# A change to a kernel

A Trainium2 kernel in raw Bass. Each change is traced through the code before it is run; then its result is given, and at the end why.

## The inputs

From the reference program:

~~~python
D_MODEL = 1024
BATCH = 1
SEQ = 512
DEPTH = 2
GRID_W = 64
CTX_LEN = 256
BRANCH_W = D_MODEL // 2
N_BRANCH = 3
M_HEADS = 4
M_DV = BRANCH_W // M_HEADS
M_DQK = M_DV // 2
M_CHUNK = 128
M_INIT = -1e30
POOL_GROUPS = 4
POOL_GC = BRANCH_W // POOL_GROUPS
POOL_WINDOWS = (2, 4, 8, 16)
NA_HEADS = 8
NA_DH = BRANCH_W // NA_HEADS
NA_KH = 8
NA_KW = 16
N_EXPERTS = 16
EXPERT_FF = D_MODEL
EC_FACTOR = 2
ROPE_BASE = 10000.0
RMS_EPS = 1e-6
N_MOD = 6
SPLIT_SIZES = (M_HEADS * M_DQK, M_HEADS * M_DQK, M_HEADS * M_DV, M_HEADS * M_DV, 4 * M_HEADS,
               POOL_GROUPS * POOL_GC, NA_HEADS * NA_DH, NA_HEADS * NA_DH, NA_HEADS * NA_DH,
               N_BRANCH * D_MODEL)
PROJ_W = sum(SPLIT_SIZES)
kernel_name = 'hybrid_mlstm_pool_natten_ecmoe_dit'
_drawn_inputs = setup_inputs
def setup_inputs(seed: int = 0) -> dict:
    key = jax.random.key(seed)
    ks = jax.random.split(key, 20)
    f32 = jnp.float32
    def nrm(k, shape, scale):
        return jax.random.normal(k, shape, f32) * scale
    D = D_MODEL
    lin = jnp.linspace(3.0, 6.0, M_HEADS, dtype=f32)
    gb_base = jnp.zeros((4, M_HEADS), f32).at[1].set(lin).at[3].set(lin)
    return {
        'x': nrm(ks[0], (BATCH, SEQ, D), 1.0),
        'c': nrm(ks[1], (BATCH, D), 1.0),
        'ctx': nrm(ks[2], (BATCH, CTX_LEN, D), 1.0),
        'c_ctx': nrm(ks[3], (D,), 1.0),
        'norm_gain': 1.0 + nrm(ks[4], (DEPTH, 4, D), 0.05),
        'ada_w': nrm(ks[5], (DEPTH, D, N_MOD * D), 0.5 * D ** -0.5),
        'ada_b': nrm(ks[6], (DEPTH, N_MOD * D), 0.02),
        'w_in': nrm(ks[7], (DEPTH, D, PROJ_W), D ** -0.5),
        'mlstm_gate_bias': gb_base[None] + nrm(ks[8], (DEPTH, 4, M_HEADS), 0.1),
        'pool_w': nrm(ks[9], (DEPTH, POOL_GROUPS, POOL_GC, POOL_GC), POOL_GC ** -0.5),
        'pool_scale': 1.0 + nrm(ks[10], (DEPTH, BRANCH_W), 0.1),
        'na_rpb': nrm(ks[11], (DEPTH, NA_HEADS, 2 * NA_KH - 1, 2 * NA_KW - 1), 0.1),
        'w_branch': nrm(ks[12], (DEPTH, N_BRANCH, BRANCH_W, D), BRANCH_W ** -0.5),
        'w_out': nrm(ks[13], (DEPTH, D, D), D ** -0.5),
        'router_w': nrm(ks[14], (DEPTH, D, N_EXPERTS), D ** -0.5),
        'w_gate': nrm(ks[15], (DEPTH, N_EXPERTS, D, EXPERT_FF), D ** -0.5),
        'w_up': nrm(ks[16], (DEPTH, N_EXPERTS, D, EXPERT_FF), D ** -0.5),
        'w_down': nrm(ks[17], (DEPTH, N_EXPERTS, EXPERT_FF, D), EXPERT_FF ** -0.5),
    }
def setup_inputs(seed=0):
    import zlib
    import numpy as np
    out = dict(_drawn_inputs(seed))
    spreads = {}
    factors = {'na_rpb': 3.789}
    for name, (base, spread) in spreads.items():
        noise = np.random.default_rng([zlib.crc32(name.encode()), seed]).standard_normal(out[name].shape)
        drawn = base * np.exp(spread * noise) if base else spread * noise
        out[name] = __import__('jax').numpy.asarray(drawn.astype(out[name].dtype))
    for name, factor in factors.items():
        out[name] = (out[name] * factor).astype(out[name].dtype)
    return out
~~~

## The kernel

This version passes the check below. Parts that the changes do not touch are left out, as marked.

~~~python
import concourse.bass as bass
from concourse import mybir
from contextlib import ExitStack
F32 = mybir.dt.float32
F32R = mybir.dt.float32r
U32 = mybir.dt.uint32
ALU = mybir.AluOpType
ACT = mybir.ActivationFunctionType
AX = mybir.AxisListType
D, S, CTX, DEPTH = 1024, 512, 256, 2
TOK = S + CTX
P = 128
KD = D // P
LT, CT = S // P, CTX // P
NT = LT + CT
BW = D // 2
KB = BW // P
MH, DV, DK = 4, 128, 64
NH, DH = 8, 64
GW, ROWS = 64, 8
NB, QC, KC = 4, 16, 32
# ... lines 22 to 31 left out
CW = 1360
# ... lines 33 to 64 left out
def build(nc, A, out):
    ctx = ExitStack()
    with ctx:
        def sb(name, width, dt=F32, parts=P):
            return ctx.enter_context(nc.sbuf_tensor(name, [parts, width], dt))
        made = {}
        def sem(name):
            if name not in made:
                made[name] = ctx.enter_context(nc.semaphore(name))
            return made[name]
# ... lines 75 to 78 left out
        x_raw = sb("x_sb", NT * D)[:, :]
        x_sb = x_raw.rearrange("p (t d) -> p t d", t=NT)
# ... lines 81 to 84 left out
        zone = sb("zone", ZW)
        def rounded(name, width, at_):
            return nc.alloc_sbuf_tensor_at(name, [P, width], F32R, offset=at_)[:, :]
        hi_r = rounded("hi_r", NT * D, zone_at).rearrange("p (k t) -> p k t", k=KD)
        lo_r = rounded("lo_r", NT * D, x_at).rearrange("p (k t) -> p k t", k=KD)
# ... lines 90 to 95 left out
        cst = sb("cst", CW)
# ... lines 97 to 100 left out
        def cut(area, off, pattern=None, width=None, parts=P, **k):
            ap = area[0:parts, off:off + width]
            return ap.rearrange(pattern, **k) if pattern else ap
# ... lines 104 to 121 left out
        mask_d = [cst[:, CMF:CMF + P], cst[:, CMB:CMB + P]]
        at = [0]
        def sm(width, pattern=None, **k):
            o = at[0]
            at[0] += width
            assert at[0] <= 3440
            return cut(small, o, pattern, width, **k)
        NP_ROWS = 100
        stage = [sm(P) for _ in range(DEPTH)]
        pcol = [sm(NP_ROWS) for _ in range(DEPTH)]
# ... lines 132 to 139 stand in the diff
        gbias = sm(16)
        gates = sm(NT * 16)
        def g64(n):
            return [sm(64, "p (r c) -> p r c", r=2) for _ in range(n)]
        lf, ga, gt1, mprev, mlast, amax, ucol, xp2 = g64(8)
        xpa = sm(192, "p (x r c) -> p x r c", x=3, r=2)
        xp0, xp1, xp3 = xpa[:, 0], xpa[:, 1], xpa[:, 2]
        dec2 = sm(24, "p (r c g) -> p r c g", r=2, c=NT)
        amx = sm(1)
        rden, dn = sm(4), sm(4)
        mx8 = sm(8)
        nmx = sm(4)
        mxA, mxS = [sm(16, "p (k s) -> p k s", k=KD) for _ in range(2)]
        rsum = sm(4)
# ... lines 154 to 160 stand in the diff
        qk_tm = cut(zone, 9216, "p (c n) -> p c n", 3072, c=NT)
        hsum = cut(zone, 12288, "p (c n) -> p c n", 3072, c=NT)
        o = Z0
# ... lines 164 to 236 left out
        PS = [ctx.enter_context(nc.psum_tensor(f"ps{i}", [P, 1024], F32)) for i in range(4)]
        def bank(j):
            return PS[j // 2][:, (j % 2) * 512:(j % 2) * 512 + 512]
        v_dram = [dram(f"v_dram{l}", (S, BW)) for l in range(DEPTH)]
        xn_dram = [dram(f"xn_dram{l}", (TOK, D)) for l in range(DEPTH)]
        x_dram = [dram(f"x_dram{l}", (S, D)) for l in range(DEPTH)]
        moe_dram = [dram("moe_dram0", (TOK, D))]
        mod_dram = dram("mod_dram", (2, D, 2))
        g_dram = [dram(f"g_dram{l}", (D, 2)) for l in range(DEPTH)]
        u_dram = [dram(f"u_dram{l}", (64, P)) for l in range(DEPTH)]
        units, filled = {}, [0] * 6
        def add(key, src, slot, pat, **k):
            filled[slot] += 1
            units[key] = (src, slot, filled[slot], pat, k)
# ... lines 251 to 257 stand in the diff
        ADA_STEP = {0: 4, 1: 5, 2: 6, 4: 7, 5: 8, 7: 9, 8: 10, 10: 11}
        O_BANKS = (6, 7, 0, 1, 2, 3)
        KN_ORDER = ((3, 0, 1, 2), (1, 3, 0, 2))
        moe_base = []
        for l in range(DEPTH):
            def nxt(key, src, slot):
                add((l,) + key, src, slot, None)
            def half_cols(name, half):
                c = dict(qk=C_QK, v=C_V, o=C_O, kn=C_KN, qn=C_QN, vn=C_VN, pu=C_PU)[name]
# ... lines 267 to 280 left out
        SPLITS = [(name, half) for name in ("qk", "v", "o", "kn", "qn", "vn", "pu") for half in HALVES.get(name, (0, 1))] \
# ... lines 282 to 294 left out
        def n1_dve(l, what, n):
            return 18 * l + {"rstd": n + n // 2 + 1, "xn": n + n // 2 + 2, "scale": 10, "low": 11 + n}[what]
# ... lines 297 to 310 left out
        def near_rows(l):
            return l > 0
        SETS = [[(0, 0, 64, 2, 0), (1, 64, 32, 4, 512)], [(0, 0, 64, 2, 0)]]
# ... lines 314 to 335 left out
        def _(pe):
            mm, tr = nc.tensor.matmul, nc.tensor.transpose
            def unit(key):
                src, slot, count, _, _ = units[key]
                pe.wait_ge(w_ready(slot), 16 * count)
# ... lines 341 to 343 left out
            def split_unit(l, *key):
                pe.wait_ge(sem("w_lo"), l * NSP + SPLITS.index(key) + 1)
# ... lines 346 to 365 left out
            def ada_columns(l, g, b):
# ... lines 367 to 369 left out
                i.then_inc(sem("ada_T"), 1)
            pe.wait_ge(sem("const_in"), 16)
            pe.wait_ge(sem("ones_set"), 1)
            for l in range(DEPTH):
                ph = NPH * l
                first = l == 0
                if first:
                    pe.wait_ge(sem("stage_in"), 80 * DEPTH)
# ... lines 378 to 381 left out
                def early_columns():
                    for t in range(NT):
                        if t % 2:
                            pe.wait_ge(sem("n1_dve"), n1_dve(l, "xn", t))
                        else:
                            pe.wait_ge(sem("n1_xn"), l * 3 + t // 2 + 1)
                        for k in range(3):
                            i = tr(PS[k][:, t * P:(t + 1) * P], xn[:, t, k * P:(k + 1) * P], ident)
                            if t == NT - 1:
                                i.then_inc(sem("n1_T"), 1)
# ... lines 392 to 395 left out
                ada_columns(l, 0, 7)
                if not first:
# ... lines 398 to 407 stand in the diff
                def to_columns(tag, tiles):
                    for k in range(KD):
                        if k == 0:
                            pe.wait_ge(sem(f"{tag}_xn"), l * NT + tiles)
                        if k >= 4:
                            pe.wait_ge(sem(f"{tag}_colL"), l * KD + k - 3)
                            if tiles > LT:
                                pe.wait_ge(sem(f"{tag}_colC"), l * KD + k - 3)
                        for t in range(tiles):
                            i = tr(PS[k % 4][:, t * P:(t + 1) * P], xn[:, t, k * P:(k + 1) * P], ident)
# ... lines 418 to 463 left out
                for u, name in enumerate(("qk", "v")):
                    banks = (QK_BANKS, V_BANKS)[u]
                    for half in range(2):
                        w = split_unit(l, name, half)
                        for t in range(NT):
                            if u and half == 0 and t:
# ... lines 470 to 478 stand in the diff
                            for k in range(4):
                                i = rows3(bank(banks[t]), 4 * half + k, k, t, w, half == 0 and k == 0, half == 1 and k == 3)
# ... lines 481 to 484 left out
                            if slot == 6:
                                select_gates()
                            if slot == 9:
# ... lines 488 to 670 left out
                for t in range(NT):
                    if t in (2, 3):
                        pe.wait_ge(sem("ada_read"), 3 * l + t)
# ... lines 674 to 742 left out
                def gain_rows(which, b):
                    for s in range(2):
# ... lines 745 to 747 left out
                        i.then_inc(sem(f"grow{which}"), 1)
# ... lines 749 to 804 left out
                def in_half(s, gi):
                    w = slot_ap(s).rearrange("p (k n) -> p k n", k=4)
                    _, c0, M, G, _ = SETS[l][gi]
# ... lines 808 to 813 left out
                def out_half(s, gi):
                    w = slot_ap(s).rearrange("p (k n) -> p k n", k=4)
                    _, _, M, G, _ = SETS[l][gi]
# ... lines 817 to 886 left out
        def _(act):
            A_ = nc.scalar.activation
            n_link = [0]
            def link(ins):
                n_link[0] += 1
                ins.then_inc(sem("act_link"), 1)
                act.wait_ge(sem("act_link"), n_link[0])
            def split(l, h):
                _, slot, count, _, _ = units[(l,) + SPLITS[h]]
                act.wait_ge(w_ready(slot), 16 * count)
                A_(unit_hi(slot, ring_r), unit_lo(slot), ACT.Copy).then_inc(sem("w_hi"), 1)
# ... lines 898 to 903 stand in the diff
                def root(tag, tiles):
                    A_(ssx[:, 0:tiles], ssx[:, 0:tiles], ACT.Sqrt, bias=epsc, scale=1.0 / D).then_inc(sem(f"{tag}_ss"), 1)
                if first:
                    act.wait_ge(sem("pcol"), 1)
                    A_(csil[:, :, 0:2], pcol[0][:, 0:16].rearrange("p (s k) -> p k s", s=2), ACT.Silu)\
                        .then_inc(sem("csil"), 1)
                def row_root(t):
                    link(A_(junk, x_sb[:, t, :], ACT.Square, accum_out=ssx[:, t:t + 1]))
                    A_(ssx[:, t:t + 1], ssx[:, t:t + 1], ACT.Sqrt, bias=epsc, scale=1.0 / D).then_inc(sem("n1_ss"), 1)
                def row_scaled(t):
                    act.wait_ge(sem("n1_dve"), n1_dve(l, "rstd", t))
                    A_(xn[:, t, :], x_sb[:, t, :], ACT.Copy, scale=rstd[:, t:t + 1]).then_inc(sem("n1_xn"), 1)
                if first:
                    act.wait_ge(sem("x_in"), 32)
# ... lines 918 to 923 left out
                else:
                    for t in range(NT + 1):
                        if t < NT:
                            act.wait_ge(sem(f"moe_in{t}"), 16)
                            link(A_(junk, xn[:, t, :], ACT.Square, accum_out=ss[:, t:t + 1]))
                            A_(ss[:, t:t + 1], ss[:, t:t + 1], ACT.Sqrt, bias=epsc, scale=1.0 / D).then_inc(sem("n3_ss"), 1)
# ... lines 930 to 937 left out
                def norm_cols(tag, tiles, dst, which):
                    if tag == "n2":
                        act.wait_ge(sem("n2_rstd"), l + 1)
                        for t in range(0, tiles, 2):
                            A_(xn[:, t, :], x_sb[:, t, :], ACT.Copy, scale=rstd[:, t:t + 1]).then_inc(sem("n2_xn"), 1)
                    else:
# ... lines 944 to 956 stand in the diff
                def u_load(u):
                    r, c = outs[u]
                    st = (FW, BWD)[r].index(c)
                    src = u_dram[l][32 * r + 4 * st:32 * r + 4 * st + 4, :].rearrange("(o h) t -> o (h t)", o=1)
                    act.dma_start(U[u % 3], src.to_broadcast([P, 512])).then_inc(sem(f"U_in{u % 3}"), 16)
                outs = scan_outputs(l)
                for t in range(NT):
                    act.wait_ge(sem("proj"), l * PER["proj"] + t + 1)
                    A_(qk_tm[:, t, 0:256], bank(QK_BANKS[t])[:, 0:256], ACT.Copy, scale=DK ** -0.5)
                    A_(qk_tm[:, t, 256:512], bank(QK_BANKS[t])[:, 256:512], ACT.Copy).then_inc(sem("proj_out"), 1)
                    if t == 0:
                        act.wait_ge(sem("gate_dve"), gate_dve(l, "fabs"))
                        link(A_(gt1[:, :, 0:24], gt1[:, :, 0:24], ACT.Exp, scale=-1.0))
                        A_(gt1[:, :, 0:24], gt1[:, :, 0:24], ACT.Ln, bias=1.0).then_inc(sem("softp"), 1)
# ... lines 971 to 980 left out
                def turned(j):
# ... lines 982 to 985 left out
                    A_(kT[:, :, c * P:(c + 1) * P], b4[:, 2:4, :], ACT.Copy).then_inc(sem("qkT"), 1)
                def decays(u):
# ... lines 988 to 990 left out
                    for h in range(MH):
                        i = A_(U[u % 3][:, h * P:(h + 1) * P], U[u % 3][:, h * P:(h + 1) * P], ACT.Exp,
                               bias=ga[:, r, 4 * st + h:4 * st + h + 1])
# ... lines 994 to 1015 left out
                for n in range(12):
                    r, c = n % 2, (FW, BWD)[n % 2][n // 2]
                    if c < nt(l):
# ... lines 1019 to 1025 left out
                        for h in range(MH):
                            x0 = 129 * (h // 2)
                            i = A_(qcs[u % 2][:, h, :], bank(2 + h % 2)[:, x0:x0 + 129], ACT.Copy,
                                   scale=xp0[:, r, 4 * (n // 2) + h:4 * (n // 2) + h + 1])
# ... lines 1030 to 1044 left out
                A_(hss[:, 0:4 * nt(l)], hss[:, 0:4 * nt(l)], ACT.Sqrt, bias=epsc, scale=1.0 / DV).then_inc(sem("hroot"), 1)
# ... lines 1046 to 1063 left out
                for f in KN_ORDER[l]:
                    act.wait_ge(sem("np"), l * PER["np"] + g + 1)
                    A_(knT[:, f, :], PS[f][:, 0:TOK], ACT.Copy).then_inc(sem("np_out"), 1)
# ... lines 1067 to 1090 left out
                def rows_B(grp):
# ... lines 1092 to 1094 left out
                    A_(rowB[grp % 2], bank(6 + grp % 2)[:, 256:512], ACT.Copy).then_inc(sem("a_B"), 1)
# ... lines 1096 to 1098 left out
                for t in range(NT):
# ... lines 1100 to 1102 left out
                    A_(vstage[t % 2] if t < LT else vctx[:, t - LT, :], bank(VN_BANKS[t]), ACT.Copy).then_inc(sem("np_out"), 1)
# ... lines 1104 to 1106 left out
                for n in range(len(steps)):
# ... lines 1108 to 1113 left out
                    A_(prT[n % 2][0][:, lo:512], bank(4)[:, lo:512], ACT.Copy).then_inc(sem("a_pT0"), 1)
# ... lines 1115 to 1130 left out
                def branch_hi(b, k):
                    A_(br_hi(b)[:, k, 0:TW(l)], brT[:, b, k, 0:TW(l)], ACT.Copy).then_inc(sem("br_hi"), 1)
                def split_branch(q):
                    act.wait_ge(sem(f"mg_in{q % 2}"), 16 * (6 * l + q // 2 + 1))
                    A_(branch_w(q, True, ring_r), branch_w(q, False), ACT.Copy).then_inc(sem("w_hi"), 1)
# ... lines 1136 to 1138 left out
                for n in range(3 * KD):
# ... lines 1140 to 1148 left out
                    A_(sg[f % 2][:, 0:TW(l)], PS[(f % 2) * 2 + 1][:, 0:TW(l)], ACT.Sigmoid).then_inc(sem("mg_sg"), 1)
                    if bi < 2 and 1 <= f <= KB:
                        branch_hi(bi + 1, f - 1)
                    if n in (19, 21):
                        act.wait_ge(sem("x_back"), l * PER["x_back"] + 32)
                        A_(wo_hi(0, n // 21), wo_lo(0, n // 21, False), ACT.Copy).then_inc(sem("br_hi"), 1)
                def wout_hi(h):
                    act.wait_ge(w_ready(1), 16 * units[l, "wout", 1][2])
                    A_(wo_hi(1, h), wo_lo(1, h, False), ACT.Copy).then_inc(sem("br_hi"), 1)
                wout_hi(0)
                phase_end(act, ph + 1)
                def put_rows(which, b):
                    for s in range(2):
                        act.wait_ge(sem(f"grow{which}"), 2 * l + s + 1)
                        i = A_(grow[:, s, :], PS[b + s][:, :], ACT.Copy)
                    i.then_inc(sem(f"growS{which}"), 1)
                for t in range(nt(l)):
                    A_(hi_r[:, :, t * P:(t + 1) * P], acc[:, :, t * P:(t + 1) * P], ACT.Copy).then_inc(sem("h_hi"), 1)
                    if t == 1:
                        wout_hi(1)
                for t in range(nt(l) + 1):
                    if t < nt(l):
                        act.wait_ge(sem("y"), l * PER["y"] + t + 1)
                        link(A_(yjunk, PS[2 + t % 2][:, :], ACT.Square, accum_out=ss[:, t:t + 1]))
                        A_(ss[:, t:t + 1], ss[:, t:t + 1], ACT.Sqrt, bias=epsc, scale=1.0 / D).then_inc(sem("yss"), 1)
# ... lines 1174 to 1180 left out
                A_(part[:, 0:TW(l)], PS[1][:, 0:TW(l)], ACT.Copy).then_inc(sem("part"), 1)
# ... lines 1182 to 1187 left out
                with act.Fori(0, NE) as e:
# ... lines 1189 to 1199 left out
                    A_(hidL.rearrange("p b g m -> p (b g m)"), bank(6), ACT.Copy).then_inc(sem("hidL"), 1)
# ... lines 1201 to 1209 left out
                if not first:
                    for t in range(LT):
                        act.wait_ge(sem("oh_add"), 4 * NE + t + 3)
                        link(A_(junk, xn[:, t, :], ACT.Square, accum_out=ss[:, t:t + 1]))
                        A_(ss[:, t:t + 1], ss[:, t:t + 1], ACT.Sqrt, bias=epsc, scale=1.0 / D).then_inc(sem("n3_ss"), 1)
        @block.vector
        def _(dve):
            V = nc.vector
            n_link = [0]
            def link(ins):
                n_link[0] += 1
                ins.then_inc(sem("dve_link"), 1)
                dve.wait_ge(sem("dve_link"), n_link[0])
            def ada_cols(l, g, b):
                dve.wait_ge(sem("ada_T"), 3 * l + g + 1)
                src = bank(b).rearrange("p (u q m) -> p u q m", u=4, q=4)[:, :, :, 0:2]
                V.tensor_tensor(modc[l][:, 16 * g:16 * g + 16, :].rearrange("p (u q) s -> p u q s", u=4), src,
                                pcol[l][:, 48 + 16 * g:64 + 16 * g].rearrange("p (u q) -> p u q", u=4)
                                .unsqueeze(3).to_broadcast([P, 4, 4, 2]), ALU.add).then_inc(sem("ada_read"), 1)
# ... lines 1229 to 1237 stand in the diff
                                     gcol[:, 2 * i + 1, :].unsqueeze(2).to_broadcast([P, 8, 2]), ALU.mult))
            def add_experts(l, t):
                dve.wait_ge(sem("n3_ss"), l * PER["n3_ss"] + t + 1)
                link(V.reciprocal(rstd[:, t:t + 1], ss[:, t:t + 1]))
                link(V.scalar_tensor_tensor(xn[:, t, :], xn[:, t, :], rstd[:, t:t + 1], grow[:, t // LT, :],
                                            ALU.mult, ALU.mult))
                V.tensor_tensor(x_sb[:, t, :], x_sb[:, t, :], xn[:, t, :], ALU.add).then_inc(sem("x_tile"), 1)
# ... lines 1245 to 1252 left out
            dve.wait_ge(sem("const_in"), 16)
            for l in range(DEPTH):
                ph = NPH * l
                first = l == 0
                if first:
# ... lines 1258 to 1263 stand in the diff
                    V.reciprocal(rstd[:, t:t + 1], ssx[:, t:t + 1]).then_inc(sem("n1_dve"), 1)
                    dve.wait_ge(sem("n1_dve"), n1_dve(l, "rstd", t))
                    if t % 2:
                        V.tensor_scalar(xn[:, t, :], x_sb[:, t, :], rstd[:, t:t + 1], None, ALU.mult).then_inc(sem("n1_dve"), 1)
# ... lines 1268 to 1270 left out
                else:
                    dve.wait_ge(sem("growS1"), l)
                    for t in range(NT):
                        add_experts(l - 1, t)
                        if t:
# ... lines 1276 to 1282 stand in the diff
                        dve.wait_ge(sem("n2_ss"), l + 1)
                        link(V.reciprocal(rstd[:, 0:tiles], ssx[:, 0:tiles]))
                        dve.sem_inc(sem("n2_rstd"), 1)
                        for t in range(1, tiles, 2):
                            V.tensor_scalar(xn[:, t, :], x_sb[:, t, :], rstd[:, t:t + 1], None, ALU.mult)\
                                .then_inc(sem("n2_xn"), 1)
# ... lines 1289 to 1305 stand in the diff
                V.memset(mprev[:, :, 0:4], NEG)
                dve.wait_ge(sem("gate_pe"), gate_pe(l, "gsel"))
                dve.wait_ge(sem("gw_in"), 48 * (l + 1))
                b7 = bank(7)
                g4 = gates.rearrange("p (r c x) -> p r c x", r=2, c=NT)
                link(V.tensor_tensor(g4, b7[:, 0:96].rearrange("p (r c x) -> p r c x", r=2, c=NT),
                                     gbias.rearrange("p (r x) -> p r x", r=2).unsqueeze(2).to_broadcast([P, 2, NT, 8]), ALU.add))
# ... lines 1313 to 1321 left out
                V.tensor_tensor(lf[:, :, 0:24], lf[:, :, 0:24], gt1[:, :, 0:24], ALU.subtract).then_inc(sem("gate_dve"), 1)
# ... lines 1323 to 1351 left out
                for t in range(LT):
                    dve.wait_ge(sem("proj_out"), l * PER["proj_out"] + t + 1)
                    qk = qk_tm[:, t, :].rearrange("p (h d) -> p h d", d=DK)
# ... lines 1355 to 1365 left out
                    V.tensor_tensor(qk_tm[:, t, :], t_rope[0], t_rope[1], ALU.add).then_inc(sem("rope"), 1)
# ... lines 1367 to 1431 left out
                def fin(grp):
                    kind, hg, b, _ = steps[grp * 2]
                    dve.wait_ge(sem("a_B"), l * PER["a_B"] + grp + 1)
                    src, mul = bank(6 + grp % 2)[:, 0:256], rowB[grp % 2]
                    if kind == "L":
                        dst = brT[:, 2, 2 * hg:2 * hg + 2, 0:S].rearrange("p f (r b q) -> p f r b q", r=ROWS, b=NB)[:, :, :, b, ::-1]
                        src, mul = [x.rearrange("p (f r q) -> p f r q", f=2, r=ROWS) for x in (src, mul)]
                    else:
                        dst = brT[:, 2, 2 * hg:2 * hg + 2, S + b * P:S + (b + 1) * P]
                        src, mul = [x.rearrange("p (f q) -> p f q", f=2) for x in (src, mul)]
                    V.tensor_tensor(dst, src, mul, ALU.mult).then_inc(sem("a_fin"), 1)
# ... lines 1443 to 1488 left out
                for n, gi in enumerate(POOL_ORDER):
                    w = WINDOWS[gi]
                    dve.wait_ge(sem("pu"), l * PER["pu"] + n + 1)
                    src, dst, step = pu, pA, 1
                    while step < w:
                        link(V.tensor_tensor(dst[:, gi, 0:PADW + 1 - 2 * step], src[:, gi, 0:PADW + 1 - 2 * step],
                                             src[:, gi, step:PADW + 1 - step], ALU.add))
                        src, dst, step = dst, (pB, pA)[dst is pB], 2 * step
# ... lines 1497 to 1513 left out
                for n in range(3 * KD):
                    bi, f = n // KD, n % KD
                    dve.wait_ge(sem("mg_sg"), l * PER["mg_sg"] + n + 1)
                    dst = sg[f % 2] if bi else acc[:, f]
                    V.tensor_tensor(dst[:, 0:TW(l)], sg[f % 2][:, 0:TW(l)], PS[(f % 2) * 2][:, 0:TW(l)],
                                    ALU.mult).then_inc(sem("mg_free"), 1)
# ... lines 1520 to 1523 left out
                for t in range(nt(l)):
                    dve.wait_ge(sem("h_hi"), l * PER["h_hi"] + KD + t + 1)
                    V.tensor_tensor(acc_r[:, :, t * P:(t + 1) * P], acc[:, :, t * P:(t + 1) * P],
                                    hi_r[:, :, t * P:(t + 1) * P].bitcast(F32), ALU.subtract).then_inc(sem("br_lo"), 1)
# ... lines 1528 to 1533 left out
                for t in range(nt(l)):
# ... lines 1535 to 1538 left out
                    V.tensor_tensor(x_sb[:, t, :], x_sb[:, t, :], ytmp[t % 2], ALU.add).then_inc(sem("y_free"), 1)
# ... lines 1540 to 1585 left out
                for s, c0, M, _, _ in SETS[l]:
                    i = V.tensor_scalar(idx_f[c0:c0 + M, :], bank(1)[c0:c0 + M, NE * s:NE * s + NE], float(S * s), None, ALU.add)
# ... lines 1588 to 1590 left out
                for g in range(len(SETS[l])):
                    V.tensor_copy(gval[:, g, :], bank(1)[:, 32 + 48 * g:48 + 48 * g])
                    i = V.tensor_copy(sidx[:, g, :] if first else idxf, bank(1)[:, 96 + 48 * g:112 + 48 * g])
# ... lines 1594 to 1600 stand in the diff
                        V.tensor_tensor(xeT[:, :, c0:c0 + cw], ps[:, :, c0:c0 + cw],
                                        eA[:, :, s:s + 1].to_broadcast([P, KD, cw]), ALU.mult)
                    dve.drain()
                    for s, c0, cw in [(0, 0, 64)] + ([(1, 64, 32)] if first else []):
                        i = V.tensor_tensor(xeT[:, :, c0:c0 + cw], xeT[:, :, c0:c0 + cw],
                                            eS[:, :, s:s + 1].to_broadcast([P, KD, cw]), ALU.add)
# ... lines 1607 to 1629 left out
                with dve.Fori(0, NE) as e:
# ... lines 1631 to 1649 left out
                    V.tensor_tensor(hidm[:, 0:512], gsil[:, 0:512], bank(3), ALU.mult).then_inc(sem("hid"), 1)
# ... lines 1651 to 1669 left out
        def _(pool):
            G = nc.gpsimd
            def split(l, h, parts=1):
                slot = units[(l,) + SPLITS[h]][1]
                if h < 2:
                    pool.wait_ge(w_ready(slot), 16 * units[(l,) + SPLITS[h]][2])
                    G.tensor_copy(unit_hi(slot, ring_r), unit_lo(slot)).then_inc(sem("p_hi"), 1)
# ... lines 1677 to 1684 left out
            pool.wait_ge(sem("const_in"), 16)
            for l in range(DEPTH):
# ... lines 1687 to 1700 left out
                def weighted(n):
# ... lines 1702 to 1704 left out
                    G.tensor_tensor(vws[n % 2], v_ext[:, (FW, BWD)[r][st]], xp1[:, r, 4 * st:4 * st + 4].unsqueeze(2)
                                    .to_broadcast([P, MH, 129]), ALU.mult).then_inc(sem("m_vw"), 1)
# ... lines 1707 to 1748 left out
                pool.dma_start(pw, A["pool_w"][l].rearrange("g p n -> p g n")).then_inc(sem("pw_in"), 16)
# ... lines 1750 to 1754 left out
                for n in range(3 * KD):
# ... lines 1756 to 1759 left out
                    if bi:
                        pool.wait_ge(sem("mg_free"), l * PER["mg_free"] + n + 1)
                        G.tensor_tensor(acc[:, f, 0:TW(l)], acc[:, f, 0:TW(l)], sg[f % 2][:, 0:TW(l)], ALU.add)\
                            .then_inc(sem("mg_added"), 1)
                    if n in (19, 21):
                        h = n // 21
                        pool.wait_ge(sem("br_hi"), l * PER["br_hi"] + 13 + h)
                        G.tensor_tensor(wo_lo(0, h), wo_lo(0, h, False), wo_hi(0, h).bitcast(F32), ALU.subtract)\
# ... lines 1768 to 1774 stand in the diff
                        pool.dma_start(dst.rearrange("p (h k) s -> p h (k s)", h=2),
                                       mod_dram[i].rearrange("(h p k) s -> p h (k s)", h=2, p=P)).then_inc(sem("mod_in"), 16)
                phase_end(pool, ph + 2)
# ... lines 1778 to 1793 left out
                with pool.Fori(0, NE) as e:
# ... lines 1795 to 1797 left out
                    if first:
# ... lines 1799 to 1801 left out
                        for g, (_, _, M, parts, c) in enumerate(SETS[l]):
                            W = D // parts
                            G.indirect_dma_start(moe_dram[l][0:TW(l), :].rearrange("t (j n) -> (t j) n", n=W),
                                                 bass.IndirectOffsetOnAxis(ap=iprev[:, g:g + 1], axis=0),
                                                 ytm[:, c:c + W], None, compute_op=ALU.add).then_inc(sem("y_added"), 16)
# ... lines 1807 to 1811 left out
        def _(sp):
            last = [None] * 6
            def load(key):
                src, slot, count, _, _ = units[key]
                if last[slot]:
                    sp.wait_ge(sem(last[slot][0]), last[slot][1])
                nk = src.shape[1]
# ... lines 1819 to 1833 stand in the diff
                        src = A["rpb"]
                        src = bass.AP(src.tensor, src.offset + (l * NH + hg * 4) * 15 * RPW + (7 - r) * RPW,
                                      [[1, QC], [15 * RPW, 4], [1, 496]])
                        sp.dma_start(tab[hg][r * QC:(r + 1) * QC, :, 0:496], src).then_inc(sem("tab_in"), 16)
                def load_values(grp):
# ... lines 1839 to 1841 left out
                    rows = v_dram[l].rearrange("(j c) n -> j c n", c=GW)
                    for j in range(ROWS):
                        sp.dma_start(vw[grp % 2][(j % 4) * KC:(j % 4 + 1) * KC, j // 4, :],
                                     rows[j, KSTART[b]:KSTART[b] + KC, :]).then_inc(sem(f"vw_in{grp % 2}"), 16)
# ... lines 1846 to 1850 left out
                def load_vectors():
                    sp.wait_ge(sem("pads_set"), 1)
                    sp.dma_start(gw[:, :, 0:16], w_in[l][:, C_G:C_G + 16].rearrange("(k p) n -> p k n", p=P)).then_inc(sem("gw_in"), 16)
# ... lines 1854 to 1862 stand in the diff
                    if key[1:] == ("pu", 1):
                        for i in range(2):
                            sp.wait_ge(sem(f"v_out{i}"), 32 * l + 32)
# ... lines 1866 to 1871 stand in the diff
                        for t in range(NT if l == 0 else 0):
                            sp.dma_start(moe_dram[l][t * P:(t + 1) * P, :], A["zeros"]).then_inc(sem("zero_out"), 16)
# ... lines 1874 to 1897 left out
                sp.dma_start(grow_y.rearrange("p d s -> p (d s)"), g_dram[l].rearrange("d s -> (d s)").unsqueeze(0).to_broadcast([P, 2 * D])).then_inc(sem("x_back"), 16)
                for s, t0, t1 in [(0, 0, LT), (1, LT, NT)][:len(streams(l))]:
                    src = (A["x"][0], A["ctx"][0])[s] if l == 0 else x_dram[l]
                    sp.dma_start(x_sb[:, t0:t1, :], src.rearrange("(t p) d -> p t d", p=P)).then_inc(sem("x_back"), 16)
# ... lines 1902 to 1917 left out
                if near_rows(l):
                    sp.wait_ge(sem("phase"), 4 * (NPH * l + 3))
                    sp.dma_start(iota, A["iota"]).then_inc(sem("iota_in"), 16)
# ... lines 1921 to 1923 left out
                        sp.sem_inc(sem("sp_turn"), 1)
                        expert_unit(e, s)
# ... lines 1926 to 1939 stand in the diff
                sp.wait_ge(sem("x_tile"), (DEPTH - 1) * PER["x_tile"] + t + 1)
                sp.dma_start(out[0, t * P:(t + 1) * P, :], x_sb[:, t, :]).then_inc(sem("out"), 16)
            sp.wait_ge(sem("out"), 16 * LT)
_INS = ["x", "c", "ctx", "c_ctx", "norm_gain", "ada_w", "ada_b", "w_in", "mlstm_gate_bias", "pool_w", "pool_scale",
# ... lines 1944 to 1962 left out
~~~

## The check

Each version is built for the chip and then run in the instruction-level simulator with its race detector on. The run must end, and the outputs must be finite and agree with the reference within bounds. A version can fail by a data race, a semaphore race, a deadlock, NaN or inf, wrong values, a read of memory that it has not written, or a refusal by the build. The simulator fills memory that was never written with NaN and refuses most reads of bytes that still belong to an earlier tile.

## Change 1, to the kernel above

~~~diff
--- before.py
+++ after.py
@@ -132,8 +132,9 @@
         csil = sm(KD * 32, "p (k m) -> p k m", k=KD)
         modc = [sm(96, "p (m s) -> p m s", m=48) for _ in range(DEPTH)]
         cA = [sm(16, "p (k s) -> p k s", k=KD) for _ in range(2)]
-        cS = [sm(16, "p (k s) -> p k s", k=KD) for _ in range(2)]
         cG = [sm(16, "p (k s) -> p k s", k=KD) for _ in range(2)]
+        def cS(l, i):
+            return modc[l][:, 24 * i:24 * i + 8, :]
         ss, ssx, rstd = sm(NT), sm(NT), sm(NT)
         gw = sm(KD * 32, "p (k n) -> p k n", k=KD)
         rw = sm(KD * 32, "p (k n) -> p k n", k=KD)
@@ -154,7 +155,6 @@
         rrec = sm(4)
         hss, hrr = sm(4 * NT), sm(4 * NT)
         epsc = sm(1)
-        hF = cut(zone, 18432, "p (k t) -> p k t", 6144, k=KD)
         part = cut(zone, 28976, None, TOK)
         brT = cut(zone, 6144, "p (b k t) -> p b k t", 9216, b=3, k=KB)
         Z0 = 15360
@@ -251,7 +251,7 @@
         w_in, ada, wbr, wout = A["w_in"], A["ada_w"], A["w_branch"], A["w_out"]
         def kn512(w, c):
             return w[:, c:c + 512].rearrange("(k p) n -> p k n", p=P)
-        ORDER = ((("ada", 0), 0), (("ada", 1), 1), (("ada", 2), 2), (("ada", 3), 0), (("qk", 0), 1), (("qk", 1), 2), (("v", 0), 0),
+        ORDER = ((("ada", 0), 0), (("ada", 1), 1), (("ada", 2), 2), (("ada", 3), 3), (("qk", 0), 1), (("qk", 1), 2), (("v", 0), 0),
                  (("v", 1), 1), (("ada", 4), 2), (("ada", 5), 0), (("ada", 6), 1), (("ada", 7), 2), (("ada", 8), 0), (("o", 0), 1),
                  (("ada", 9), 2), (("ada", 10), 0), (("ada", 11), 2), (("o", 1), 0), (("kn", 1), 2), (("kn", 0), 1), (("qn", 0), 0),
                  (("qn", 1), 2), (("vn", 0), 1), (("vn", 1), 0), (("pu", 0), 2), (("pu", 1), 0))
@@ -398,10 +398,9 @@
                     early_columns()
                 for k in range(3, KD):
                     if k == 3:
-                        pe.wait_ge(sem("ada_read"), 3 * l + 1)
-                    else:
-                        for x in ("n1_colL", "n1_colC"):
-                            pe.wait_ge(sem(x), l * KD + k - 3)
+                        pe.wait_ge(sem("n1_dve"), n1_dve(l, "scale", 0))
+                    if k >= 4:
+                        pe.wait_ge(sem("n1_dve"), n1_dve(l, "low", k - 4))
                     for t in range(NT):
                         i = tr(PS[k % 4][:, t * P:(t + 1) * P], xn[:, t, k * P:(k + 1) * P], ident)
                     i.then_inc(sem("n1_T"), 1)
@@ -470,9 +469,7 @@
                                 pe.wait_ge(sem("proj_out"), l * PER["proj_out"] + t)
                             slot = 12 * u + 6 * half + t
                             if slot < 6 and slot % 2 == 0:
-                                for x in ("n1_colL", "n1_colC"):
-                                    pe.wait_ge(sem(x), l * KD + 5 + slot // 2)
-                                pe.wait_ge(sem("n1_dve"), n1_dve(l, "low", 3))
+                                pe.wait_ge(sem("n1_dve"), n1_dve(l, "low", 4 + slot // 2))
                             if slot == 6:
                                 pe.wait_ge(sem("n1_dve"), n1_dve(l, "low", KD - 1))
                                 gate_weights()
@@ -898,6 +895,15 @@
             def ada_rows(l, g, b):
                 act.wait_ge(sem("ada_done"), 12 * l + 4 * g + 4)
                 A_(modr[g], bank(b).rearrange("p (u n) -> p u n", u=4), ACT.Copy).then_inc(sem("ada_rows"), 1)
+            act.dma_start(cst[:, :], A["tables"]).then_inc(sem("const_in"), 16)
+            for l in range(DEPTH):
+                rows = ((0, 8, A["c"][0].rearrange("(k p) -> k p", p=P)),
+                        (8, 16, A["c_ctx"].rearrange("(k p) -> k p", p=P)),
+                        (16, 48, A["norm_gain"][l].rearrange("g (k p) -> (g k) p", p=P)),
+                        (48, 96, A["ada_b"][l].rearrange("(k p) -> k p", p=P)),
+                        (96, 100, A["pool_scale"][l].rearrange("(k p) -> k p", p=P)))
+                for r0, r1, src in rows:
+                    act.dma_start(stage[l][r0:r1, :], src).then_inc(sem("stage_in"), 16)
             for l in range(DEPTH):
                 ph = NPH * l
                 first = l == 0
@@ -944,13 +950,13 @@
                         act.wait_ge(sem("n1_dve"), n1_dve(l, "scale", 0))
                     for k in range(KD):
                         act.wait_ge(sem(f"{tag}_T"), l * KD + k + 1)
-                        A_(dst[:, k, 0:S], PS[k % 4][:, 0:S], ACT.Identity, bias=cS[which][:, k, 0:1],
-                           scale=cA[which][:, k, 0:1]).then_inc(sem(f"{tag}_colL"), 1)
-                        if tag == "n1":
+                        A_(PS[k % 4][:, 0:S] if dst is None else dst[:, k, 0:S], PS[k % 4][:, 0:S], ACT.Identity,
+                           bias=cS(l, which)[:, k, 0:1], scale=cA[which][:, k, 0:1]).then_inc(sem(f"{tag}_colL"), 1)
+                        if dst is None:
                             act.wait_ge(sem("n1_colL"), l * KD + k + 1)
                             act.wait_ge(sem("n1_colC"), l * KD + k + 1)
-                            A_(hi_r[:, k, :], hF[:, k, :], ACT.Copy).then_inc(sem("h_hi"), 1)
-                norm_cols("n1", NT, hF, 0)
+                            A_(hi_r[:, k, :], PS[k % 4][:, 0:TOK], ACT.Copy).then_inc(sem("h_hi"), 1)
+                norm_cols("n1", NT, None, 0)
                 split(l, 2)
                 act.wait_ge(sem("narrow"), 2 * l + 1)
                 A_(part, PS[3][:, 0:TOK], ACT.Copy).then_inc(sem("part"), 1)
@@ -1229,9 +1235,16 @@
                 dve.wait_ge(sem("ada_read"), 3 * l + g + 1)
             def in_scale(l, i):
                 gcol = pcol[l][:, 16:48].rearrange("p (g k) -> p g k", g=4)
-                V.tensor_copy(cS[i], modc[l][:, 24 * i:24 * i + 8, :])
-                link(V.tensor_scalar(cA[i], modc[l][:, 24 * i + 8:24 * i + 16, :], 1.0, None, ALU.add))
-                link(V.tensor_tensor(cA[i], cA[i], gcol[:, 2 * i, :].unsqueeze(2).to_broadcast([P, 8, 2]), ALU.mult))
+                link(V.tensor_tensor(cA[i], modc[l][:, 24 * i + 8:24 * i + 16, :],
+                                     gcol[:, 2 * i, :].unsqueeze(2).to_broadcast([P, 8, 2]), ALU.mult))
+            def first_scale(l, b):
+                dve.wait_ge(sem("ada_T"), 3 * l + 1)
+                gcol = pcol[l][:, 16:48].rearrange("p (g k) -> p g k", g=4)
+                src = bank(b).rearrange("p (u q m) -> p u q m", u=4, q=4)[:, :, :, 0:2]
+                link(V.tensor_tensor(src[:, 2:4], src[:, 2:4], pcol[l][:, 56:64].rearrange("p (u q) -> p u q", u=2)
+                                     .unsqueeze(3).to_broadcast([P, 2, 4, 2]), ALU.add))
+                link(V.tensor_tensor(cA[0].rearrange("p (u q) s -> p u q s", u=2), src[:, 2:4],
+                                     gcol[:, 0, :].rearrange("p (u q) -> p u q", u=2).unsqueeze(3).to_broadcast([P, 2, 4, 2]), ALU.mult))
             def out_gain(l, i):
                 gcol = pcol[l][:, 16:48].rearrange("p (g k) -> p g k", g=4)
                 link(V.tensor_tensor(cG[i], modc[l][:, 24 * i + 16:24 * i + 24, :],
@@ -1258,6 +1271,9 @@
                     dve.wait_ge(sem("stage_T"), 1)
                     for j in range(DEPTH):
                         link(V.tensor_copy(pcol[j], bank(0)[:, j * P:j * P + NP_ROWS]))
+                        for i in range(2):
+                            scale_b = pcol[j][:, 56 + 24 * i:64 + 24 * i]
+                            link(V.tensor_scalar(scale_b, scale_b, 1.0, None, ALU.add))
                     dve.sem_inc(sem("pcol"), 1)
                 def row_scaled(t):
                     dve.wait_ge(sem("n1_ss"), l * NT + t + 1)
@@ -1276,7 +1292,7 @@
                             row_scaled(t - 1)
                     row_scaled(NT - 1)
                 ada_cols(l, 0, 7)
-                in_scale(l, 0)
+                first_scale(l, 7)
                 dve.sem_inc(sem("n1_dve"), 1)
                 def norm_cols(tag, tiles, dst, which):
                     if tag == "n2":
@@ -1289,17 +1305,18 @@
                     if tiles > LT:
                         for k in range(KD):
                             dve.wait_ge(sem(f"{tag}_T"), l * KD + k + 1)
-                            V.tensor_scalar(dst[:, k, S:TOK], PS[k % 4][:, S:TOK], cA[which][:, k, 1:2],
-                                            cS[which][:, k, 1:2], ALU.mult, ALU.add).then_inc(sem(f"{tag}_colC"), 1)
+                            V.tensor_scalar(PS[k % 4][:, S:TOK] if dst is None else dst[:, k, S:TOK], PS[k % 4][:, S:TOK],
+                                            cA[which][:, k, 1:2], cS(l, which)[:, k, 1:2], ALU.mult, ALU.add)\
+                                .then_inc(sem(f"{tag}_colC"), 1)
                             if tag == "n1" and k:
                                 low_parts(k - 1)
                 def low_parts(k):
                     dve.wait_ge(sem("h_hi"), l * PER["h_hi"] + k + 1)
                     if k == 0 and not first:
                         dve.wait_ge(sem("x_out"), 16)
-                    V.tensor_tensor(lo_r[:, k, :], hF[:, k, :], hi_r[:, k, :].bitcast(F32), ALU.subtract)\
+                    V.tensor_tensor(lo_r[:, k, :], PS[k % 4][:, 0:TOK], hi_r[:, k, :].bitcast(F32), ALU.subtract)\
                         .then_inc(sem("n1_dve"), 1)
-                norm_cols("n1", NT, hF, 0)
+                norm_cols("n1", NT, None, 0)
                 low_parts(KD - 1)
                 V.memset(v_ext[:, :, :, DV:DV + 1], 1.0)
                 V.memset(Cst, 0.0)
@@ -1594,7 +1611,7 @@
                 link(i)
                 link(V.tensor_copy(icur[0:ns, :], gidx[0:ns, 0:1]))
                 phase_end(dve, ph + 3)
-                eA, eS = (mxA, mxS) if near_rows(l) else (cA[1], cS[1])
+                eA, eS = (mxA, mxS) if near_rows(l) else (cA[1], cS(l, 1))
                 def modulate(tag_e):
                     ps = PS[0][:, :].rearrange("p (k c) -> p k c", k=KD)
                     for s, c0, cw in [(0, 0, 64)] + ([(1, 64, 32)] if first else []):
@@ -1768,7 +1785,7 @@
                             .then_inc(sem("m_vw"), 1)
                 phase_end(pool, ph + 1)
                 if near_rows(l):
-                    for i, src in enumerate((cA[1], cS[1])):
+                    for i, src in enumerate((cA[1], cS(l, 1))):
                         pool.dma_start(mod_dram[i].rearrange("(k p) s -> p k s", p=P), src).then_inc(sem("mod_out"), 16)
                     pool.wait_ge(sem("mod_out"), 32)
                     for i, dst in enumerate((mxA, mxS)):
@@ -1819,15 +1836,6 @@
                 dst = slot_ap(slot)[:, 0:nk * src.shape[2]]
                 sp.dma_start(dst.rearrange("p (k n) -> p k n", k=nk), src).then_inc(w_ready(slot), 16)
                 last[slot] = released[key]
-            sp.dma_start(cst[:, :], A["tables"]).then_inc(sem("const_in"), 16)
-            for l in range(DEPTH):
-                rows = ((0, 8, A["c"][0].rearrange("(k p) -> k p", p=P)),
-                        (8, 16, A["c_ctx"].rearrange("(k p) -> k p", p=P)),
-                        (16, 48, A["norm_gain"][l].rearrange("g (k p) -> (g k) p", p=P)),
-                        (48, 96, A["ada_b"][l].rearrange("(k p) -> k p", p=P)),
-                        (96, 100, A["pool_scale"][l].rearrange("(k p) -> k p", p=P)))
-                for r0, r1, src in rows:
-                    sp.dma_start(stage[l][r0:r1, :], src).then_inc(sem("stage_in"), 16)
             for l in range(DEPTH):
                 def load_tables(hg):
                     for r in range(ROWS):
@@ -1854,9 +1862,6 @@
                     sp.dma_start(rw[:, :, 0:NE], A["router_w"][l].rearrange("(k p) n -> p k n", p=P)).then_inc(sem("gw_in"), 16)
                     sp.dma_start(gbias, A["mlstm_gate_bias"][l].rearrange("(o g) h -> o (g h)", o=1).to_broadcast([P, 16]))\
                         .then_inc(sem("gw_in"), 16)
-                if l == 0:
-                    sp.dma_start(x_sb[:, 0:LT, :], A["x"][0].rearrange("(t p) d -> p t d", p=P)).then_inc(sem("x_in"), 16)
-                    sp.dma_start(x_sb[:, LT:NT, :], A["ctx"][0].rearrange("(t p) d -> p t d", p=P)).then_inc(sem("x_in"), 16)
                 def early(k_):
                     return k_[0] > 0 and k_[1] == "ada" and k_[3] < 4
                 for key in [k_ for k_ in units if k_[0] == l and k_[1] not in ("bg", "wout") and not early(k_)]:
@@ -1866,6 +1871,9 @@
                         load_values(0)
                         load_values(1)
                     load(key)
+                    if key == (0, "ada", 0, 0):
+                        sp.dma_start(x_sb[:, 0:LT, :], A["x"][0].rearrange("(t p) d -> p t d", p=P)).then_inc(sem("x_in"), 16)
+                        sp.dma_start(x_sb[:, LT:NT, :], A["ctx"][0].rearrange("(t p) d -> p t d", p=P)).then_inc(sem("x_in"), 16)
                     if key[1:] == ("qk", 0):
                         load_vectors()
                     if key[1:] == ("vn", 0):
@@ -1926,14 +1934,13 @@
                 for s in range(6):
                     last[s] = ("unit_done", l * PER["unit_done"] + 6 * NE - 5 + s)
                 if l + 1 < DEPTH:
-                    for j in range(3):
+                    for j in range(4):
                         load((l + 1, "ada", l + 1, j))
                 if l == 0:
                     sp.wait_ge(sem("y_added"), 16 * len(SETS[l]) * NE)
                     for t in range(nt(l)):
                         sp.dma_start(xn[:, t, :], moe_dram[l][t * P:(t + 1) * P, :]).then_inc(sem(f"moe_in{t}"), 16)
                 if l + 1 < DEPTH:
-                    load((l + 1, "ada", l + 1, 3))
                     sp.wait_ge(sem("x_tile"), l * PER["x_tile"] + NT)
                     sp.dma_start(x_dram[l + 1].rearrange("(t p) d -> p t d", p=P), x_sb[:, 0:LT, :]).then_inc(sem("x_out"), 16)
             for t in range(LT):
~~~

### Trace

1. The hunks, in order.
   - `cS` tiles in `small` become `modc[l][:, 24*i:24*i+8, :]`.
   - `hF` (zone 18432 to 24576) goes.
   - `("ada", 3)` moves from weight slot 0 to slot 3.
   - PE gets new waits on `n1_dve` for the k loop and for qk slots 0, 2, 4.
   - Table and `stage` DMAs move from SP to the ACT queue.
   - `norm_cols("n1")` on ACT and DVE works in place in `PS[k % 4]`; `low_parts` reads PSUM.
   - DVE: `in_scale` shrinks, `first_scale` writes PSUM bank 7, and `pcol` gets +1 on the scale biases.
   - `eS` and the `mod_dram` source use `cS(l, 1)`.
   - SP: `x_in` loads follow the first ada unit; layer 1's four ada units load together before `moe_in`.

2. `cS`. Who writes those bytes before a read? `ada_cols(l, 0, 7)` writes `modc[l][:, 0:16]` and waits on `ada_read`; g=1 writes 16:32, which holds 24:32 for i=1. ACT's n1 use waits for `n1_dve` "scale", raised after that. `cS(l, i)[:, k, 0:1]` is [P, 1], a legal pointer scalar. `modc` has one area per layer, so layer 1 does not overwrite layer 0's shifts. The pool DMA source is a [P, 8, 2] view, like the old one. Settled.

3. The +1. `pcol[j][:, 56 + 24*i:64 + 24*i]` is 56:64 and 80:88. Biases begin at column 48, so these are modulation indices 8:16 and 32:40. `in_scale` reads `24*i+8:24*i+16`, the same indices for i=0 and i=1. `out_gain` reads 16:24 and 40:48, untouched. Each copy and add is linked before `pcol` is raised, so the same-engine hazard the Trainium skill describes for VectorE is covered. Values agree: (raw + b + 1) times the gain.

4. `first_scale`. Bank 7 as u=4, q=4, m=32 is 512 columns; `src[:, 2:4]` is indices 8:16. `ada_cols` has read raw bank 7 into `modc` without changing it, so the bias is not added twice. Each `tensor_tensor` has one PSUM and one SBUF input, with fp32 output, legal by the skill's PSUM page. The in-place add is linked before the multiply; the multiply is linked before `sem_inc`.
   Can PE write bank 7 too soon? Transposes for k=3, t=4,5 land at `PS[3]` columns 512 to 767, which is bank 7. PE now waits for "scale", 18*l+10. DVE increments are six rstd plus three odd xn, 9, then scale as the tenth. So the wait needs both PSUM operations done. The dropped `ada_read` wait is implied.

5. In-place columns. For k=0: PE writes `PS[0]`; ACT rewrites columns 0:512 (bank 0), DVE rewrites 512:768 (bank 1). Different banks, no collision. ACT then waits `n1_colL` and `n1_colC` for k+1 before copying 0:768 to `hi_r`. DVE meanwhile may run `low_parts(k-1)` on another `PS` tensor or `colC(k+1)`, also another. DVE reads `PS[k % 4]` only after `h_hi` k+1, which ACT's copy increments.
   Could PE overwrite early? k=4 waits low 0, k=5 low 1, k=7 low 3; that is the last reader of `PS[k-4]`. Index check: "low" is 11+n, so low 0 is 18*l+11, the first increment after scale, and low 7 is 18*l+18, the layer's total.

6. Does this chain cycle? DVE order is colC0, colC1, low0, colC2, low1, colC3, low2, colC4, low3. colC4 needs T4, which needs low0, already issued. colC7 needs T7, which needs low3, issued after colC4. low7 comes after the loop and needs h_hi 8, which needs colC7. ACT k needs colC k, which precedes low(k) in DVE order. No cycle.

7. Projection. Slot 0 waits low 4, slot 2 low 5, slot 4 low 6; the old waits were on columns 5, 6 and 7 of the same `PS` cycle, so `PS[0]`, `PS[1]` and `PS[2]` are freed in the same pairing. low 4 also covers `hi_r` and `lo_r` for k 0 to 3 used by half 0. Slot 6 waits low 7 before `gate_weights` and half 1, covering `PS[3]` and k 4 to 7. `QK_BANKS` is left out, but the pairing is kept.

8. `low_parts` and ACT operands: the subtraction has one PSUM input and one SBUF input, and writes `lo_r` in SBUF. ACT `Identity` PSUM to PSUM is fp32, legal. `hi_r` rounding now reads the same fp32 values from PSUM. The layer 1 `x_out` wait stays before the first `lo_r` write.

9. DMA moves. `const_in` still gets 16; `stage_in` gets 5*16*2 = 160 = `80 * DEPTH`. ACT issues these before its first wait, so PE and DVE can progress. `x_in` still gets 32 before ACT squares rows. SP has one unit in front of x; that load has no wait because `last[0]` is None. Nothing cycles.

10. Slot 3. The count comes from `filled[slot]`, so `w_ready(3)` becomes 16 for ada 3, and `v` half 0 becomes the second unit in slot 0 automatically. SP's wait for v uses the release of ada 0. Whether the expert counters absorb the additional slot 3 unit depends on `moe_base`, whose lines are left out; it is named as a base beside `filled`.
    Does slot 3 overlap live bytes at layer 0's start or beside `xn`? `slot_ap` and `xn` are left out. The removal of `hF` frees 6144 columns, more than one 4096-column slot. PE consumes ada 3 before `ada_T` and scale, so later `hi_r`, `v_ext` and `Cst` writes come after it. For layer 1, `last[3]` waits for `unit_done` of the experts, `6 * NE - 5 + 3`, before the new load. `moe_in` into `xn` follows without waiting for ada 3; disjointness is not decided by the printed lines, and no printed line shows an overlap.

11. Remaining readers. `eS` in `modulate` is DVE reading `modc` written far earlier with a wait. `near_rows(1)` uses `mxS` from the `mod_dram` round trip, whose source bytes are unchanged after ada_cols g=1. The n2 path keeps its `dst` and its old column waits, since `dst is None` holds only for n1.

12. Forecast. The riskiest new access is the in-place PSUM modulation read by two engines; it closes through `n1_colL`/`n1_colC`, `h_hi` and `n1_dve(l, "low", k - 4)`. The remaining doubt is slot 3's placement and its counters in unseen lines. No fault follows from the printed code, so the version is expected to pass.

Verdict before the run: it passes the check (chance of passing: 81 in 100).

### Result

The version passed the check. It also gave the right result on a Trainium2 chip.

## Why change 1 passed

A near version failed with a data race:

~~~text
PsumBankConflict: PSUM bank conflict (core 0): DVE READ(ps3) and the earlier PE WRITE(ps3) both use PSUM bank 7, partitions 0-31, and nothing orders them: the earlier instruction is PE instruction #158 and engine DVE is only synchronized with PE instructions through #152.
Prior Instruction I-231 :  PE Matmult out=[dt.float32@ps3_set+640:[[1024, 128], [1, 128]]] in=[dt.float32@cst_set:[[1360, 128], [1, 128]], dt.float32@zone_set+17792:[[29744, 128], [1, 128]]] start_tensor_calc=True stop_tensor_calc=True is_transpose=True tile_size=(128, 128) tile_position=(0, 0)  update:S[n1_T]++1
[cut]
~~~

From that version to this one:

~~~diff
--- before.py
+++ after.py
@@ -399,5 +399,5 @@
                 for k in range(3, KD):
                     if k == 3:
-                        pe.wait_ge(sem("ada_read"), 3 * l + 1)
+                        pe.wait_ge(sem("n1_dve"), n1_dve(l, "scale", 0))
                     if k >= 4:
                         pe.wait_ge(sem("n1_dve"), n1_dve(l, "low", k - 4))
~~~

The tightest place is PSUM bank 7. `first_scale(l, 7)` reads and rewrites that bank after `ada_cols` has raised `ada_read`; the old `in_scale` worked from `modc` and `cA` in SBUF, so `ada_read` was enough there. The k = 3 transposes with t = 4 and 5 write `PS[3]` columns 512 to 767, which lie in bank 7. `first_scale` uses bank columns 256 to 511, so no bytes overlap. The rule is in the Trainium skill's PSUM page and the message: two engines conflict by bank and quadrant, whatever the columns.

`pe.wait_ge(sem("n1_dve"), n1_dve(l, "scale", 0))` closes it. That count, 18*l+10, is raised only after both linked operations of `first_scale`.

The near version waited for `ada_read` at 3*l+1 instead. Its message names PE #158 at `ps3_set+640`, which is t = 5, while DVE was synchronised only through #152. The DVE instruction is not named; it is likely a read in `first_scale`, since `ada_cols` precedes `ada_read` and the context columns wait for `n1_T`.

The chip ran the passing version correctly. The near version on a chip is not run; by the skill page an overlap there raises `PSUM_COLLISION` and can return wrong data.

The trace in hindsight. The forecast was right. Step 4 decided it: it asked whether PE can write bank 7 too soon and counted scale as the tenth `n1_dve` increment, six rstd plus three odd xn plus one, which recounts correctly. Step 7 has one false phrase: "the old waits were on columns 5, 6 and 7". The old counts were 5, 6 and 7, that is, k = 4, 5 and 6; its pairing with low 4, 5 and 6 still holds. Step 10 rested on left-out lines for slot 3's placement and `moe_base`, and step 7 for `QK_BANKS`; the pass settles those doubts for this run. Step 12 ranked the in-place modulation as riskiest, while the run of the near version points to the wait that step 4 closed.

To carry over. When a consumer that worked from an SBUF copy is moved to read the PSUM bank itself, check that the next TensorE writer of that bank waits for the new last access, even where the columns are disjoint.
